# A change to a kernel

A Trainium2 kernel in raw Bass. Each change is traced through the code before it is run; then its result is given, and at the end why.

## The inputs

From the reference program:

~~~python
D_MODEL = 1024
BATCH = 1
SEQ = 256
DEPTH = 2
CHUNK = 64
Q_BLOCK = 128
N_EVEN = (DEPTH + 1) // 2
N_ODD = DEPTH // 2
DN_ALPHA = (2.0 * DEPTH) ** 0.25
DN_BETA = (8.0 * DEPTH) ** -0.25
LN_EPS = 1e-5
RMS_EPS = 1e-6
GLA_HEADS = 4
GLA_DK = 64
GLA_DV = 128
GLA_GATE_RANK = 16
GLA_TAU = 16.0
GLA_QK = GLA_HEADS * GLA_DK
GLA_V = GLA_HEADS * GLA_DV
GLA_SPLITS = (GLA_QK, GLA_QK, GLA_V, GLA_V, GLA_GATE_RANK)
GLA_IN = sum(GLA_SPLITS)
GLA_OFFSETS = tuple(int(o) for o in np.cumsum(GLA_SPLITS)[:-1])
RW_HEADS = 8
RW_N = 64
RW_W = RW_HEADS * RW_N
RW_DECAY_RANK = 64
RW_A_RANK = 64
RW_GATE_RANK = 160
RW_GN_EPS = 64e-5
RW_SPLITS = (RW_W, RW_W, RW_W, RW_DECAY_RANK, RW_A_RANK, RW_GATE_RANK)
RW_IN = sum(RW_SPLITS)
RW_OFFSETS = tuple(int(o) for o in np.cumsum(RW_SPLITS)[:-1])
EVEN_IN = GLA_IN + RW_IN
EVEN_MIX = GLA_V + RW_W
MLA_HEADS = 16
MLA_NOPE = 64
MLA_ROPE = 32
MLA_V = 64
MLA_Q_RANK = 768
MLA_KV_RANK = 256
MLA_MIX = MLA_HEADS * MLA_V
HEAD_DIM = 64
def setup_inputs(seed=0):
    out = dict(first_inputs(seed))
    for name, value in second_inputs(seed + 1).items():
        if name != "x":
            out[name + "_2"] = value
    return out
def setup_inputs(seed=0):
    import zlib
    import numpy as np
    out = dict(_drawn_inputs(seed))
    spreads = {}
    factors = {'gla_gate_w2': 3.734,
     'gla_gate_b': 8.0,
     'gla_norm_g': 8.0,
     'rwkv_w2': 3.457,
     'rwkv_a0': 7.562,
     'rwkv_k_k': 8.0,
     'rwkv_k_a': 8.0,
     'rwkv_r_k': 3.765,
     'rwkv_ln_g': 8.0,
     'rwkv_ln_b': 8.0,
     'mla_q_norm_g': 8.0,
     'mla_kv_norm_g': 8.0,
     'e_norm_2': 8.0,
     'e_qk_norm_2': 8.0,
     'e_sinks_2': 14.626,
     'e_mem_norm_2': 8.0,
     'o_norm_2': 7.483,
     'o_qk_norm_2': 8.0,
     'o_mem_norm_2': 8.0}
    for name, (base, spread) in spreads.items():
        noise = np.random.default_rng([zlib.crc32(name.encode()), seed]).standard_normal(out[name].shape)
        drawn = base * np.exp(spread * noise) if base else spread * noise
        out[name] = __import__('jax').numpy.asarray(drawn.astype(out[name].dtype))
    for name, factor in factors.items():
        out[name] = (out[name] * factor).astype(out[name].dtype)
    return out
~~~

## The kernel

This version passes the check below. Parts that the changes do not touch are left out, as marked.

~~~python
from contextlib import ExitStack
import numpy as np
import concourse.bass as bass
from concourse import mybir
F32 = mybir.dt.float32
F32R = mybir.dt.float32r
I32 = mybir.dt.int32
U32 = mybir.dt.uint32
ALU = mybir.AluOpType
ACT = mybir.ActivationFunctionType
AX = mybir.AxisListType.X
P = 128
S = 256
TOK = S // P
D = 1024
KD = D // P
ALPHA = (2.0 * 2) ** 0.25
FFN = 2816
KF = FFN // P
PIECE = 8 * 256
NRAW = 4
NHI = 3
# ... lines 23 to 28 left out
NL, NP_, NT_ = 3, 4, 2
# ... lines 30 to 34 left out
def build(nc, ctx, io, out):
    names = {}
    def sem(name):
        if name not in names:
            names[name] = ctx.enter_context(nc.semaphore(name))
        return names[name]
    used = [0]
    def sb(name, cols, shape=None, dt=F32):
        return ctx.enter_context(nc.sbuf_tensor(name, [P, cols], dt))
    def fm(ap, w=S):
        return ap.rearrange("p (t w) -> p t w", w=w)
    ARENA = 23296
    at_ = -(-nc.sbuf_base // 32) * 32
    arena = sb("arena", ARENA)
# ... lines 49 to 57 left out
    xres = fm(sb("xres", KD * S)[:, :])
    memn = fm(sb("memn", KD * S)[:, :])
    xn = fm(sb("xn", KD * S)[:, :])
    sq = fm(sb("sq", KD * S)[:, :])
    ident = sb("ident", P)
    ones = sb("ones", P)
# ... lines 64 to 71 left out
    prow = sq[:, 7, :]
    pcol = sb("pcol", 2 * P)
# ... lines 74 to 76 left out
    sinks = sb("sinks", 8)
    stat = sb("stat", 3 * S)
# ... lines 79 to 85 left out
    prm, row_loads, at = {}, [], [0]
    def rows(name, src, n, width=P, dup=False):
# ... lines 88 to 100 left out
    for nm in ("rwkv_w0", "rwkv_a0", "rwkv_k_k", "rwkv_k_a", "rwkv_r_k", "rwkv_ln_g", "rwkv_ln_b", "gla_gate_b",
               "gla_norm_g", "mla_q_norm_g", "mla_kv_norm_g", "e_norm_2", "e_mem_norm_2", "o_norm_2",
               "o_mem_norm_2"):
# ... lines 104 to 111 left out
    def col(name, i=0):
        return pcol[:, prm[name] + i:prm[name] + i + 1]
# ... lines 114 to 119 left out
    def plan(stage, n=1):
        for i in range(n):
            plan_at(stage, i)
    def bank(stage, i=0):
        return banks[where[stage, i][0]]
    def full_of(stage, i=0):
        b, turn = where[stage, i]
        return full[b], turn + 1
    def free_of(stage, i=0):
        b, turn = where[stage, i]
        return free[b], turn + 1
    pieces, splits, arrivals = [], [], [0] * NRAW
    def piece(w, kt, cols, done, split=True, k0=0):
# ... lines 133 to 141 left out
    def unit(stage, i, w, kt, cols, split=True):
        plan_at(stage, i)
# ... lines 144 to 153 stand in the diff
    for n, c in (("pr", 1552), ("pk", 2064), ("pv", 2576)):
# ... lines 155 to 177 left out
    for c in range(2):
        plan(f"w{c}", 2)
        plan(f"u{c}", 1)
        if c == 0:
            plan("g0", 1)
# ... lines 183 to 194 stand in the diff
        for j in range(NG):
# ... lines 196 to 220 stand in the diff
            plan_at("mv", 2 * half + t)
        piece(io["mla_w_kv_b"][0], 2, [(1024 * half, 1024 * half + 1024)], full_of("mv", 2 * half + 1), split=False)
# ... lines 223 to 241 left out
    cq = take(6 * S)
    ckv = take(2 * S)
    ky = take(S)
    rtmp = take(4 * S)
    tab = take(8 * S)
# ... lines 247 to 251 left out
    mla_end = cur[0]
# ... lines 253 to 260 stand in the diff
        "e": dict(w=io["e_w_in_2"][0], mem=io["e_w_mem_kv_2"][0], tiles=12,
# ... lines 262 to 276 left out
    hq = take(16 * S)
    hv = take(TOK * 768, 768)
    hmv = take(TOK * S)
    zg = take(8 * S)
# ... lines 281 to 304 left out
    SPEC["e"]["jobs"], SPEC["o"]["jobs"] = jobs_e, jobs_o
# ... lines 306 to 313 stand in the diff
                unit(f"{tag}h{nm}", u, sp_["w"], KD, c)
            plan(f"{tag}{late[0]}ss", late[1])
# ... lines 316 to 353 left out
    gqk = take(4 * S)
    gg = take(4 * S)
# ... lines 356 to 367 left out
    sgt = fm(arena[:, 2 * KF * S:2 * KF * S + 4 * S])
# ... lines 369 to 374 stand in the diff
    w_g2 = early[:, 768:1792].rearrange("p (t n) -> p t n", t=2)
    glr = early[:, 1792:2048]
    rotm = sb("rotm", 32)
    invf = sb("invf", 1)
    pos_i = tab.rearrange("p t w -> p (t w)")[:, 0:S].bitcast(I32)
    arrived = [sem(f"arrived{s}") for s in range(NRAW)]
    def normed(n):
        return sem("tile_ready"), (8, 16, 30, 38)[n]
    class Steps:
        def __init__(self, eng, own):
            self.eng, self.own, self.counts = eng, own, {}
        def __call__(self, ins, s=None, n=None, wait=True):
# ... lines 387 to 390 left out
            if wait:
                self.eng.wait_ge(s, n)
    block = ctx.enter_context(nc.Block())
    @block.sync
# ... lines 395 to 400 stand in the diff
            o = 0
            for a, b in p["cols"]:
                src = p["w"][p["k0"] * P:(p["k0"] + p["kt"]) * P, a:b].rearrange("(k p) n -> p k n", p=P)
                sp.dma_start(dst[:, :, o:o + b - a], src).then_inc(arrived[p["slot"]], 16)
                o += b - a
        for h in range(2):
            for i in (2 * h, 2 * h + 1):
                sp.wait_ge(*free_of("x_out", i))
            sp.dma_start(out[0].rearrange("(t p) n -> p t n", p=P)[:, :, 512 * h:512 * h + 512],
                         xout[:, :, 512 * h:512 * h + 512]).then_inc(sem("stored"), 16)
        sp.wait_ge(sem("stored"), 32)
# ... lines 412 to 430 stand in the diff
        step(nc.gpsimd.memset(ones64[64:128, 64:128], 1.0))
        for c, v in enumerate((1e-5, 1e-6, 64e-5, 1.0, 10 * float(np.log(2.0)), 0.0)):
            step(nc.gpsimd.memset(cb[:, c:c + 1], v))
        step(nc.gpsimd.memset(rp[:, :, 0:1], 0.0))
        step(nc.gpsimd.tensor_scalar(nident[:, :], ident[:, 0:16], -1.0, None, ALU.mult), sem("ones_ready"))
# ... lines 436 to 447 left out
        step(nc.gpsimd.affine_select(out=rv[:, 0], in_=rv[:, 0], compare_op=ALU.not_equal, fill=-1.0, base=-1,
                                     pattern=[[-2, 16]], channel_multiplier=1))
        step(nc.gpsimd.affine_select(out=rv[:, 1], in_=rv[:, 1], compare_op=ALU.not_equal, fill=1.0, base=0,
                                     pattern=[[-2, 16]], channel_multiplier=1))
        step(nc.gpsimd.memset(mask_b[:, :], 0.0))
        for c in (64, 3 * P - 64):
# ... lines 454 to 459 stand in the diff
            a = ones if m == 64 else same[2 * m]
            step(nc.gpsimd.tensor_tensor(cross[m][:, :], a[:, :], same[m][:, :], ALU.subtract))
        step(nc.gpsimd.memset(Lm, 0.0), sem("l_zero"))
        for a in (Xm, XTm):
            v = a.rearrange("p g (h j) -> p (g h) j", j=P)
            step(nc.gpsimd.tensor_copy(v, ident[:, :].unsqueeze(1).broadcast_to([P, 16, P])), sem("xx_ready"))
# ... lines 466 to 477 left out
        pool.wait_ge(*full_of("nxt64_3", 0))
# ... lines 479 to 484 left out
                     sem("y_split"))
# ... lines 486 to 495 stand in the diff
        step(nc.gpsimd.iota(dist_c[:, P:3 * P], pattern=[[-1, 2 * P]], base=P, channel_multiplier=1,
                            allow_small_or_imprecise_dtypes=True))
        step(nc.gpsimd.memset(mask_c, 0.0))
        for a, b, base in ((0, P, 0), (P, 3 * P, P)):
            step(nc.gpsimd.affine_select(out=dist_w[:, a:b], in_=dist_c[:, a:b], compare_op=ALU.is_ge, fill=BIG,
                                         base=P - 1 - base, pattern=[[1, b - a]], channel_multiplier=-1))
            for t, src, v in ((dist_w, dist_w, BIG), (dist_c, dist_c, BIG), (mask_c, mask_c, NEG)):
# ... lines 503 to 508 stand in the diff
    def _(pe):
        mm = nc.tensor.matmul
        def claim(stage, i=0):
            b, turn = where[stage, i]
            if turn:
                pe.wait_ge(free[b], turn)
            return banks[b]
        def close(ins, stage, i=0):
            ins.then_inc(full_of(stage, i)[0], 1)
        at_piece = [0]
        n_split, tiles_due = [0], []
        def operand(n):
            tiles_due.append(n_split[0])
            n_split[0] += n
        def weights():
            q = pieces[at_piece[0]]
            at_piece[0] += 1
            if q["split"] is None:
                pe.wait_ge(arrived[q["slot"]], q["here"])
                parts = [raw[q["slot"]]]
            else:
                pe.wait_ge(sem("low_done"), q["split"] + 1)
                parts = [whi[q["split"] % NHI], wlo[q["slot"]]]
            return [w[:, 0:q["kt"] * q["n"]].rearrange("p (k n) -> p k n", k=q["kt"]) for w in parts]
# ... lines 533 to 537 left out
        def gemm(stage, i, w, x, cols, rows=0, kt=KD):
            b = claim(stage, i)
            arriving = tiles_due.pop() if tiles_due else None
            for j, (a, z) in enumerate(cols):
                d = b[rows:rows + z - a, j * S:j * S + S]
                for k in range(kt):
                    if arriving is not None and j == 0:
                        pe.wait_ge(sem("x_split"), arriving + k + 1)
                    last = products(d, [lambda k, v=v: v[:, k, a:z] for v in w], x, k, k == 0, k == kt - 1)
            close(last, stage, i)
        TWO = [(0, P), (P, 2 * P)]
        def tokens(stage, i, x, w, kt=KD):
            b = claim(stage, i)
            for t in range(TOK):
                d = b[:, t * S:t * S + S]
                for k in range(kt):
                    xt = [lambda k, v=v: v(k)[:, t * P:t * P + P] for v in x]
                    last = products(d, xt, [lambda k, v=v: v[:, k, 0:S] for v in w], k, k == 0, k == kt - 1)
            close(last, stage, i)
        def small_gemm(stage, i, tiles, rhs, kt=1):
# ... lines 558 to 562 left out
        def transposes(stage, i, blocks):
            b = claim(stage, i)
            for j, src in enumerate(blocks):
                last = nc.tensor.transpose(b[:, j * P:j * P + P], src, ident[:, :])
            close(last, stage, i)
        def total(stage, i, src, mat, n=S):
            b = claim(stage, i)
            for k, t in enumerate(src):
                last = mm(b[:, 0:n], mat[:, :], t, start=(k == 0), stop=(k == len(src) - 1))
            close(last, stage, i)
        xr = [lambda k: xres[:, k, :]]
        xs = [lambda k: xh[:, k, :], lambda k: xl[:, k, :]]
        pe.wait_ge(sem("x_here"), 16)
# ... lines 576 to 593 stand in the diff
        small_gemm("gla_z", 0, [lambda k, j=j: w_gla[:, j * P:j * P + P] for j in range(2)], lambda k: glr[0:16, :])
# ... lines 595 to 742 left out
        for u in range(2):
            pe.wait_ge(*free_of("ry", u))
            total("rmean", u, [kk[:, 2 * u:2 * u + 2, :]], ones64, 512)
# ... lines 746 to 758 stand in the diff
                    pe.wait_ge(sem("lnsq_ready"), 4 * n + k // 2 + 1)
                last = mm(b[:, 0:S], ones[:, :], xn[:, k, :], start=(k == 0), stop=(k == KD - 1))
            close(last, f"{tag}_var")
        def ffn(i):
            operand(KD)
# ... lines 764 to 775 stand in the diff
                    if half:
# ... lines 777 to 803 stand in the diff
                     [(P * h, P * h + 64) for h in (2 * u, 2 * u + 1)], kt=2)
# ... lines 805 to 810 left out
        pe.wait_ge(*free_of("kpe"))
# ... lines 812 to 827 left out
        def attention(tag, jobs):
            n = len(jobs)
            for t in range(n + LO):
# ... lines 831 to 855 left out
                if t >= LO:
# ... lines 857 to 872 left out
                    else:
                        last.then_inc(sem("even_out"), 1)
# ... lines 875 to 878 left out
        for i in range(8):
# ... lines 880 to 887 stand in the diff
            for u in range(late[1]):
                ss[0] += 1
                pe.wait_ge(sem("headsq"), ss[0])
                s_ = 2 * ((ss[0] - 1) % 4)
                total(f"{tag}{late[0]}ss", u, [sq[:, s_:s_ + 2, :]], ones64, 512)
# ... lines 893 to 902 stand in the diff
                for u in range(len(cols)):
# ... lines 904 to 927 left out
    def _(act):
        step = Steps(act, sem("act_step"))
        A = nc.scalar.activation
        def frees(ins, stage, i=0, wait=True):
            s, n = free_of(stage, i)
            step(ins, s, n, wait)
        def evac(stage, i, dst, cols=512, func=ACT.Copy, scale=1.0, rows=slice(0, P)):
            act.wait_ge(*full_of(stage, i))
            src = bank(stage, i)[rows, 0:cols]
            if len(dst.shape) == 3:
                src = src.rearrange("p (a b) -> p a b", a=dst.shape[1])
            frees(A(dst, src, func, scale=scale), stage, i)
        def inv_sqrt(dst, src, scale, eps, stage=None, i=0, done=None, tmp=None):
            tmp = dst if tmp is None else tmp
            frees(A(tmp, src, ACT.Ln, bias=eps, scale=scale), stage, i)
            step(A(dst, tmp, ACT.Exp, scale=-0.5), done)
        at_split = [0]
        def ahead():
            q = splits[at_split[0]]
            at_split[0] += 1
            act.wait_ge(arrived[q["slot"]], q["here"])
            if q["split"] >= NHI:
                act.wait_ge(*splits[q["split"] - NHI]["done"])
            n = q["kt"] * q["n"]
            step(A(whi[q["split"] % NHI][:, 0:n], raw[q["slot"]][:, 0:n], ACT.Copy), sem("high_done"), wait=False)
        def high(k, src):
            step(A(xh[:, k, :], src, ACT.Copy), sem("xh_ready"), wait=False)
        at_tile = [0]
        def highs(tiles):
            for k, src in enumerate(tiles):
# ... lines 958 to 972 stand in the diff
        ahead()
# ... lines 974 to 976 left out
# ... lines 977 to 987 stand in the diff
        step(A(gcum, gcum, ACT.Ln, bias=ONE), sem("gln_ready"))
        for n, nm in enumerate("rkv"):
# ... lines 990 to 997 left out
        for v, dst, nm in ((0, sg, "rwkv_w0"), (2, av, "rwkv_a0")):
# ... lines 999 to 1022 left out
        step(A(e0, sg, ACT.Exp, scale=-KAPPA), sem("rexp_ready"))
        step(A(e1, dref, ACT.Exp, scale=-KAPPA), sem("rexp_ready"))
        step(A(ei, dref, ACT.Exp, scale=KAPPA), sem("rexp_ready"))
# ... lines 1026 to 1053 left out
        def norm(tag, n):
            act.wait_ge(*full_of(f"{tag}_mean"))
            frees(A(stat[:, 2 * S:3 * S], bank(f"{tag}_mean")[:, 0:S], ACT.Copy, scale=-1.0 / D), f"{tag}_mean")
            for h in range(4):
                act.wait_ge(sem("cent_ready"), 4 * n + h + 1)
                step(A(xn[:, 2 * h:2 * h + 2, :], sq[:, 2 * h:2 * h + 2, :], ACT.Square), sem("lnsq_ready"),
                     wait=False)
            act.wait_ge(*full_of(f"{tag}_var"))
            inv_sqrt(stat[:, 0:S], bank(f"{tag}_var")[:, 0:S], 1 / D, EPS_LN, f"{tag}_var", 0, sem("ln_rstd"))
            if n < 3:
                highs([xres[:, k, :] for k in range(KD)])
            else:
                at_tile[0] += KD
        def ffn(i):
            for j in range(NG):
                if j >= 2:
                    act.wait_ge(sem("hid_ready"), NG * i + j - 1)
                s_ = 2 * (j % 2)
# ... lines 1072 to 1082 stand in the diff
        for u in range(2):
# ... lines 1084 to 1087 left out
            ahead()
# ... lines 1089 to 1122 stand in the diff
            ahead()
        nmx, nev = [0], [0]
        def attention(tag, jobs):
            n = len(jobs)
            for t in range(n + LT):
                if t < n:
# ... lines 1129 to 1134 left out
                    src = bank(f"{tag}_s{t}") if mem else lg[:, t % NL]
# ... lines 1136 to 1154 left out
                        act.wait_ge(sem("even_out"), nev[0])
# ... lines 1156 to 1168 left out
        def square_pair(tag, nm, u, tile):
# ... lines 1170 to 1175 left out
            s_ = 2 * (p_ % 4)
            step(A(sq[:, s_:s_ + 2, :], hq[:, tile:tile + 2, :], ACT.Square), sem("headsq"))
        def rstd_pair(tag, nm, u):
            p_ = nh[1]
            nh[1] += 1
            act.wait_ge(*full_of(f"{tag}{nm}ss", u))
            if p_ >= 4:
                act.wait_ge(sem("hn_ready"), 2 * (p_ - 3))
            s_ = 2 * (p_ % 4)
            inv_sqrt(hrs[:, s_:s_ + 2, :], fm(bank(f"{tag}{nm}ss", u)[:, :]), 1 / 64.0, EPS_RMS,
# ... lines 1186 to 1197 stand in the diff
            for n in range(1 if tag == "e" else 3):
                ahead()
            evac(f"{tag}mk", 1, hmv.rearrange("p t w -> p (t w)"))
            square_pair(tag, "mk", 0, sp_["tiles"])
            late, tile = ("mk", 1), 0
# ... lines 1203 to 1229 left out
    def _(dve):
        step = Steps(dve, sem("dve_step"))
        V = nc.vector
        def frees(ins, stage, i=0, wait=True):
            s, n = free_of(stage, i)
            step(ins, s, n, wait)
        def full_bank(stage, i=0):
            dve.wait_ge(*full_of(stage, i))
            return bank(stage, i)
        def bc(ap, n):
            return ap.unsqueeze(1).broadcast_to([ap.shape[0], n, ap.shape[1]])
        def stt(out_, a, scalar, b, op0, op1):
            return V.scalar_tensor_tensor(out=out_, in0=a, scalar=scalar, in1=b, op0=op0, op1=op1)
        at_split, at_tile = [0], [0]
        def ahead():
            q = splits[at_split[0]]
            at_split[0] += 1
            dve.wait_ge(sem("high_done"), q["split"] + 1)
            n, s = q["kt"] * q["n"], q["slot"]
            h_ = whi[q["split"] % NHI][:, 0:n].bitcast(F32)
            step(V.tensor_tensor(wlo[s][:, 0:n], raw[s][:, 0:n], h_, ALU.subtract),
                 sem("low_done"), wait=False)
        def low(k, src):
# ... lines 1253 to 1268 stand in the diff
        dve.wait_ge(sem("gln_ready"), 1)
        step(stt(gb, gb, 0.0, gcum, ALU.min, ALU.subtract))
        dve.wait_ge(sem("ones_ready"), 1)
# ... lines 1272 to 1274 left out
        def mix(t0, n, done, rows=P):
# ... lines 1276 to 1284 left out
        for n, nm in enumerate("rkv"):
# ... lines 1286 to 1384 left out
        for nm, dst, mask, z in (("lak", Mm, supper, 1), ("lrb", Lm, upper, 2), ("lrk", GTm, upper, 3)):
# ... lines 1386 to 1413 left out
        def norm(tag, n):
            dve.wait_ge(*free_of(f"{tag}_mean"))
            for h in range(4):
                r_ = slice(2 * h, 2 * h + 2)
                step(V.tensor_tensor(sq[:, r_, :], xres[:, r_, :], bc(stat[:, 2 * S:3 * S], 2), ALU.add),
                     sem("cent_ready"), wait=False)
            dve.wait_ge(sem("ln_rstd"), n + 1)
            for k in range(KD):
                step(stt(sq[:, k, :], sq[:, k, :], col("ln_g", 8 * n + k), stat[:, 0:S], ALU.mult, ALU.mult))
                step(V.tensor_scalar(xres[:, k, :], sq[:, k, :], col("ln_b", 8 * n + k), None, ALU.add),
                     sem("tile_ready"), wait=(n == 3))
                if n < 3 and k:
# ... lines 1426 to 1433 stand in the diff
                s_, r_ = 2 * (j % 2), slice(2 * j, 2 * j + 2)
# ... lines 1435 to 1438 left out
                step(V.tensor_tensor(hid_l[:, r_, :], g_, hid_h[:, r_, :].bitcast(F32), ALU.subtract),
                     sem("hid_ready"), wait=False)
# ... lines 1441 to 1448 left out
        for k in range(KD):
            low(k, ya[:, k, :] if k < 4 else kk[:, k - 4, :])
# ... lines 1451 to 1491 stand in the diff
        def rope(stage, i, x, n, done):
# ... lines 1493 to 1497 left out
        rope("krot", 0, ky[64:96, 0:1, :], 1, sem("kpe_ready"))
# ... lines 1499 to 1501 left out
        dve.wait_ge(sem("sinks_here"), 16)
# ... lines 1503 to 1568 left out
        def norm_pairs(tag, nm, u, tile, sp_):
# ... lines 1570 to 1572 left out
            s_ = 2 * (p_ % 4)
            for k in range(2):
# ... lines 1575 to 1577 left out
                step(stt(hq[:, tile + k, :], hq[:, tile + k, :], g_, hrs[:, s_ + k, :], ALU.mult, ALU.mult),
# ... lines 1579 to 1589 stand in the diff
                     sem("tile_ready"), wait=False)
                if k:
                    low(k - 1, xn[:, k - 1, :])
# ... lines 1593 to 1598 stand in the diff
                for u in range(len(cols)):
# ... lines 1600 to 1635 left out
    arrays, io = {}, {}
# ... lines 1637 to 1639 left out
        io[name] = nc.dram_tensor(f"in_{name}", a.shape, _mybir.dt.from_np(a.dtype), kind="ExternalInput").ap()
    inv = _np.float32(10000.0) ** (-_np.arange(0, 32, 2, dtype=_np.float32) / _np.float32(32))
    arrays["in_inv_freq"] = _np.repeat(inv.astype(_np.float32), 2).reshape(32, 1)
    io["inv_freq"] = nc.dram_tensor("in_inv_freq", (32, 1), F32, kind="ExternalInput").ap()
# ... lines 1644 to 1647 left out
~~~

## The check

Each version is built for the chip and then run in the instruction-level simulator with its race detector on. The run must end, and the outputs must be finite and agree with the reference within bounds. A version can fail by a data race, a semaphore race, a deadlock, NaN or inf, wrong values, a read of memory that it has not written, or a refusal by the build. The simulator fills memory that was never written with NaN and refuses most reads of bytes that still belong to an earlier tile.

## Change 1, to the kernel above

~~~diff
--- before.py
+++ after.py
@@ -144,10 +144,10 @@
         piece(w, kt, cols, full_of(stage, i), split)
     w_even = io["even_w_in"][0]
     plan("x_in", 4)
+    for nm, c in (("gqk", 0), ("gv", 512), ("gg", 1024)):
+        for u in range(2):
+            unit(nm, u, w_even, KD, [(c + 256 * u, c + 256 * u + 256)])
     plan("prow", 1)
-    for nm, c in (("gqk", 0), ("gv", 512), ("gg", 1024)):
-        for u in range(2):
-            unit(nm, u, w_even, KD, [(c + 256 * u, c + 256 * u + 256)])
     unit("lora", 0, w_even, KD, [(3088, 3344)])
     unit("lora", 1, w_even, KD, [(3344, 3376), (1536, 1552)], split=False)
     plan("gla_z", 1)
@@ -183,12 +183,13 @@
     plan("ry", 2)
     plan("rmean", 2)
     plan("rvar", 2)
-    def plan_out(tag, w):
+    def plan_out(tag, w, ln=None):
         for u in range(4):
+            if u == 3 and ln:
+                plan(f"{ln}_mean")
             unit(f"{tag}_out", u, w, KD, [(256 * u, 256 * u + 256)])
-    def plan_ln(tag):
-        plan(f"{tag}_mean", 1)
-        plan(f"{tag}_var", 1)
+        if ln:
+            plan(f"{ln}_var")
     NG = FFN // 256
     def plan_ffn(i):
         gu = io["ffn_w_gate_up"][i]
@@ -196,25 +197,30 @@
             for u in range(2):
                 c = FFN * u + 256 * j
                 unit(f"gu{i}_{j}", u, gu, KD, [(c, c + 256)])
+        if i == 0:
+            plan("mem_in", 4)
         for n in range(KD):
+            if n == KD - 1:
+                plan(f"ln{2 * i + 1}_mean")
             plan(f"dn{i}_{n}", 1)
             for half in range(2):
                 done = full_of(f"dn{i}_{n}") if half else (sem("half_used"), KD * i + n + 1)
                 piece(io["ffn_w_down"][i], KF // 2, [(P * n, P * n + P)], done, k0=KF // 2 * half)
-        plan_ln(f"ln{2 * i + 1}")
-    plan_out("even", io["even_w_out"][0])
-    plan_ln("ln0")
+        if i == 0:
+            plan("mem_ms", 1)
+        plan(f"ln{2 * i + 1}_var")
+    plan_out("even", io["even_w_out"][0], "ln0")
     plan_ffn(0)
-    plan("mem_in", 4)
-    plan("mem_ms", 1)
     w_mla = io["mla_w_in"][0]
+    unit("ckv", 0, w_mla, KD, [(768, 1024)])
+    unit("kpe", 0, w_mla, KD, [(1024, 1056)], split=False)
     for u in range(3):
         unit("cq", u, w_mla, KD, [(256 * u, 256 * u + 256)])
-    unit("ckv", 0, w_mla, KD, [(768, 1024)])
-    unit("kpe", 0, w_mla, KD, [(1024, 1056)], split=False)
-    plan("cq_ms", 1)
-    plan("ckv_ms", 1)
+        if u == 1:
+            plan("ckv_ms", 1)
     for half in range(2):
+        if half:
+            plan("cq_ms", 1)
         for u in range(4):
             plan_at("kvn", 4 * half + u)
         for t in range(2):
@@ -253,8 +259,7 @@
     jobs2 = [dict(q=lambda qt, h=h: mq_t[0:96, h, qt * P:qt * P + P], k=lambda a, b, h=h: mk_t[0:96, h, a:b],
                   v=lambda kt, h=h: mv_t[:, kt, h * 64:h * 64 + 64], kind="mla", head=h) for h in range(16)]
     plan_att("m", jobs2)
-    plan_out("mla", io["mla_w_out"][0])
-    plan_ln("ln2")
+    plan_out("mla", io["mla_w_out"][0], "ln2")
     plan_ffn(1)
     assert mla_end <= ARENA
     SPEC = {
@@ -306,8 +311,9 @@
     for tag in "eo":
         sp_ = SPEC[tag]
         for u in range(2):
+            if u == (tag == "e"):
+                plan(f"{tag}_ms", 1)
             unit(f"{tag}mk", u, sp_["mem"], KD, [(256 * u, 256 * u + 256)], split=False)
-        plan(f"{tag}_ms", 1)
         late = ("mk", 1)
         for nm, cols in sp_["heads"]:
             for u, c in enumerate(cols):
@@ -369,6 +375,8 @@
     xout = arena[:, 0:2048].rearrange("p (t n) -> p t n", t=2)
     xtok = arena[:, mats_at:mats_at + 2048].rearrange("p (t n) -> p t n", t=2)
     mtok = arena[:, ARENA - 2048:ARENA].rearrange("p (t n) -> p t n", t=2)
+    msq = fm(arena[:, ARENA - 2048:ARENA])
+    hm = {"e": msq, "o": sq}
     early = memn.rearrange("p t w -> p (t w)")
     w_gla = early[0:16, 0:256]
     w_wa = early[:, 256:768]
@@ -395,6 +403,14 @@
     def _(sp):
         sp.dma_start(xtok, io["x"][0].rearrange("(t p) n -> p t n", p=P)).then_inc(sem("x_here"), 16)
         for n, p in enumerate(pieces):
+            if n == NRAW:
+                sp.wait_ge(sem("prow_zero"), 1)
+                for dst, src in row_loads:
+                    sp.dma_start(dst, src).then_inc(sem("prow_here"), 16)
+                for dst, src in ((w_gla, io["gla_gate_w2"][0]), (w_wa[0:64, :], io["rwkv_w2"][0]),
+                                 (w_wa[64:128, :], io["rwkv_a2"][0]), (w_g2[:, 0, :], io["rwkv_g2"][0, 0:P, :]),
+                                 (w_g2[0:32, 1, :], io["rwkv_g2"][0, P:160, :])):
+                    sp.dma_start(dst, src).then_inc(sem("loras_here"), 16)
             if n >= NRAW:
                 sp.wait_ge(*pieces[n - NRAW]["done"])
             dst = raw[p["slot"]][:, 0:p["kt"] * p["n"]].rearrange("p (k n) -> p k n", k=p["kt"])
@@ -412,19 +428,10 @@
     @block.gpsimd
     def _(pool):
         step = Steps(pool, sem("pool_step"))
-        step(nc.gpsimd.memset(prow, 0.0), sem("prow_zero"))
-        for dst, src in row_loads:
-            pool.dma_start(dst, src).then_inc(sem("prow_here"), 16)
-        pool.dma_start(w_gla, io["gla_gate_w2"][0]).then_inc(sem("loras_here"), 16)
-        pool.dma_start(w_wa[0:64, :], io["rwkv_w2"][0]).then_inc(sem("loras_here"), 16)
-        pool.dma_start(w_wa[64:128, :], io["rwkv_a2"][0]).then_inc(sem("loras_here"), 16)
-        pool.dma_start(w_g2[:, 0, :], io["rwkv_g2"][0, 0:P, :]).then_inc(sem("loras_here"), 16)
-        pool.dma_start(w_g2[0:32, 1, :], io["rwkv_g2"][0, P:160, :]).then_inc(sem("loras_here"), 16)
-        pool.dma_start(sinks[:, 0:6], io["e_sinks_2"][0].partition_broadcast(P)).then_inc(sem("sinks_here"), 16)
-        pool.dma_start(invf[64:96, :], io["inv_freq"]).then_inc(sem("invf_here"), 16)
         step(nc.gpsimd.memset(ident[:, :], 0.0))
         step(nc.gpsimd.affine_select(out=ident[:, :], in_=ident[:, :], compare_op=ALU.not_equal, fill=1.0, base=0,
                                      pattern=[[-1, P]], channel_multiplier=1), sem("ident_ready"))
+        step(nc.gpsimd.memset(prow, 0.0), sem("prow_zero"))
         step(nc.gpsimd.memset(ones[:, :], 1.0))
         step(nc.gpsimd.memset(ones64[:, :], 0.0))
         step(nc.gpsimd.memset(ones64[0:64, 0:64], 1.0))
@@ -454,6 +461,8 @@
             step(nc.gpsimd.affine_select(out=mask_b[:, c:c + 64], in_=mask_b[:, c:c + 64], compare_op=ALU.is_ge,
                                          fill=NEG, base=-64, pattern=[[0, 64]], channel_multiplier=1),
                  sem("masks_ready"))
+        pool.dma_start(sinks[:, 0:6], io["e_sinks_2"][0].partition_broadcast(P)).then_inc(sem("sinks_here"), 16)
+        pool.dma_start(invf[64:96, :], io["inv_freq"]).then_inc(sem("invf_here"), 16)
         pool.wait_ge(*free_of("gla_ms", 1))
         pool.wait_ge(sem("gla_done"), 1)
         for m in reversed(LEVELS):
@@ -486,10 +495,21 @@
         pool.wait_ge(*normed(0))
         pool.dma_start(pos_i[64:96, :], io["positions"][0].partition_broadcast(32)).then_inc(sem("pos_here"), 16)
         pool.dma_start(mtok, io["mem_2"][0].rearrange("(t p) n -> p t n", p=P)).then_inc(sem("mem_here"), 16)
+        for i in range(4):
+            pool.wait_ge(*free_of("mem_in", i))
+        step(nc.gpsimd.tensor_tensor(msq, memn, memn, ALU.mult), sem("memsq"))
+        pool.wait_ge(sem("mem_rs"), 1)
+        step(nc.gpsimd.tensor_tensor(memn, memn, stat[:, S:2 * S].unsqueeze(1).broadcast_to([P, KD, S]), ALU.mult))
+        def mem_gains(tag):
+            for k in range(KD):
+                step(nc.gpsimd.tensor_scalar(hm[tag][:, k, :], memn[:, k, :], col(SPEC[tag]["mnorm"], k), None,
+                                             ALU.mult), sem("hm_ready"))
         pool.wait_ge(sem("kpe_ready"), 1)
         step(nc.gpsimd.tensor_copy(mk_t[64:96, :, :], ky[64:96, 0, :].unsqueeze(1).broadcast_to([32, 16, S])),
              sem("kpe_spread"))
         split_y("m")
+        pool.wait_ge(*normed(2))
+        mem_gains("e")
         pool.wait_ge(*normed(3))
         step(nc.gpsimd.iota(dist_c[:, 0:P], pattern=[[-1, P]], base=0, channel_multiplier=1,
                             allow_small_or_imprecise_dtypes=True))
@@ -503,6 +523,8 @@
                 step(nc.gpsimd.affine_select(out=t[:, a:b], in_=src[:, a:b], compare_op=ALU.is_ge, fill=v,
                                              base=base, pattern=[[-1, b - a]], channel_multiplier=1))
         step(nc.gpsimd.memset(fcum, 0.0), sem("dist_ready"))
+        pool.wait_ge(*full_of("ehcss", 1))
+        mem_gains("o")
         split_y("e")
         split_y("o")
     @block.tensor
@@ -576,18 +598,18 @@
         pe.wait_ge(sem("ident_ready"), 1)
         for i in range(4):
             transposes("x_in", i, [xtok[:, t, (2 * i + j) * P:(2 * i + j + 1) * P] for j in range(2) for t in range(2)])
+        operand(KD)
+        for u in range(2):
+            gemm("gqk", u, weights(), xs, TWO)
+        for u in range(2):
+            tokens("gv", u, xs, weights())
+        for u in range(2):
+            gemm("gg", u, weights(), xs, TWO)
         pe.wait_ge(sem("prow_here"), 16 * len(row_loads))
         transposes("prow", 0, [prow[:, 0:P], prow[:, P:2 * P]])
+        gemm("lora", 0, weights(), xs, TWO)
         for i in range(4):
             pe.wait_ge(*free_of("x_in", i))
-        operand(KD)
-        for u in range(2):
-            gemm("gqk", u, weights(), xs, TWO)
-        for u in range(2):
-            tokens("gv", u, xs, weights())
-        for u in range(2):
-            gemm("gg", u, weights(), xs, TWO)
-        gemm("lora", 0, weights(), xs, TWO)
         gemm("lora", 1, weights(), xr, [(0, 32), (32, 48)])
         pe.wait_ge(sem("loras_here"), 16 * 5)
         pe.wait_ge(*free_of("lora", 1))
@@ -746,13 +768,23 @@
         for u in range(2):
             pe.wait_ge(sem("rsq_ready"), u + 1)
             total("rvar", u, [sq[:, 2 * u:2 * u + 2, :]], ones64, 512)
-        def out_proj(tag):
+        def mean_part(ln, tiles, *units_):
+            for s_ in units_:
+                pe.wait_ge(*free_of(*s_))
+            b = bank(f"{ln}_mean") if tiles[0] else claim(f"{ln}_mean")
+            for k in tiles:
+                last = mm(b[:, 0:S], ones[:, :], xres[:, k, :], start=(k == 0), stop=(k == KD - 1))
+            if tiles[-1] == KD - 1:
+                close(last, f"{ln}_mean")
+        def out_proj(tag, ln=None):
             for u in range(4):
+                if ln and u == 3:
+                    mean_part(ln, range(4), (f"{tag}_out", 0), (f"{tag}_out", 1))
                 gemm(f"{tag}_out", u, weights(), xs, TWO)
-        def norm(tag, n, before):
-            for stage, i in before:
-                pe.wait_ge(*free_of(stage, i))
-            total(f"{tag}_mean", 0, [xres[:, k, :] for k in range(KD)], ones)
+            if ln:
+                mean_part(ln, (4, 5), (f"{tag}_out", 2))
+                mean_part(ln, (6, 7), (f"{tag}_out", 3))
+        def norm(tag, n):
             b = claim(f"{tag}_var")
             for k in range(KD):
                 if k % 2 == 0:
@@ -764,12 +796,21 @@
             for j in range(NG):
                 for u in range(2):
                     gemm(f"gu{i}_{j}", u, weights(), xs, TWO)
-            pe.wait_ge(sem("hid_ready"), NG * (i + 1))
+            if i == 0:
+                pe.wait_ge(sem("mem_here"), 16)
+                for m in range(4):
+                    transposes("mem_in", m, [mtok[:, t, (2 * m + j) * P:(2 * m + j + 1) * P]
+                                             for j in range(2) for t in range(2)])
+            ln = f"ln{2 * i + 1}"
             for n in range(KD):
+                if n == KD - 1:
+                    mean_part(ln, range(6), *[(f"dn{i}_{m}", 0) for m in range(6)])
                 b = claim(f"dn{i}_{n}")
                 for half in range(2):
                     w = weights()
                     for k in range(KF // 2):
+                        if n == 0:
+                            pe.wait_ge(sem("hid_ready"), NG * i + (KF // 2 * half + k) // 2 + 1)
                         last = products(b[:, 0:S], [lambda k, v=v: v[:, k, :] for v in w],
                                         [lambda k, v=v: v[:, KF // 2 * half + k, :] for v in (hid_h, hid_l)], k,
                                         half == 0 and k == 0, half == 1 and k == KF // 2 - 1)
@@ -777,27 +818,29 @@
                         close(last, f"dn{i}_{n}")
                     else:
                         last.then_inc(sem("half_used"), 1)
-            norm(f"ln{2 * i + 1}", 2 * i + 1, [(f"dn{i}_{n}", 0) for n in range(KD)])
+            mean_part(ln, (6,), (f"dn{i}_6", 0))
+            mean_part(ln, (7,), (f"dn{i}_7", 0))
+            if i == 0:
+                pe.wait_ge(sem("memsq"), 1)
+                total("mem_ms", 0, [msq[:, k, :] for k in range(KD)], ones)
+            norm(ln, 2 * i + 1)
         operand(KD)
-        out_proj("even")
-        norm("ln0", 0, [("even_out", u) for u in range(4)])
+        out_proj("even", "ln0")
+        norm("ln0", 0)
         ffn(0)
-        pe.wait_ge(sem("mem_here"), 16)
-        for i in range(4):
-            transposes("mem_in", i, [mtok[:, t, (2 * i + j) * P:(2 * i + j + 1) * P] for j in range(2) for t in range(2)])
-        pe.wait_ge(sem("memsq"), 1)
-        total("mem_ms", 0, [sq[:, k, :] for k in range(KD)], ones)
         operand(KD)
+        gemm("ckv", 0, weights(), xs, TWO)
+        gemm("kpe", 0, weights(), xr, [(0, 32)], rows=64)
         for u in range(3):
             gemm("cq", u, weights(), xs, TWO)
-        gemm("ckv", 0, weights(), xs, TWO)
-        gemm("kpe", 0, weights(), xr, [(0, 32)], rows=64)
-        pe.wait_ge(sem("cqsq"), 3)
-        total("cq_ms", 0, [sq[:, k, :] for k in range(6)], ones)
-        pe.wait_ge(sem("ckvsq"), 1)
-        total("ckv_ms", 0, [sq[:, 6 + k, :] for k in range(2)], ones)
+            if u == 1:
+                pe.wait_ge(sem("ckvsq"), 1)
+                total("ckv_ms", 0, [sq[:, 6 + k, :] for k in range(2)], ones)
         pe.wait_ge(sem("ckv_ready"), 2)
         for half in range(2):
+            if half:
+                pe.wait_ge(sem("cqsq"), 3)
+                total("cq_ms", 0, [sq[:, k, :] for k in range(6)], ones)
             w = weights()
             for u in range(4):
                 gemm("kvn", 4 * half + u, w, [lambda k: ckv[:, k, :]],
@@ -880,8 +923,8 @@
             pe.wait_ge(*free_of("kvn", i))
         attention("m", jobs2)
         pe.wait_ge(sem("y_split"), 8)
-        out_proj("mla")
-        norm("ln2", 2, [("mla_out", u) for u in range(4)])
+        out_proj("mla", "ln2")
+        norm("ln2", 2)
         ffn(1)
         ss = [0]
         def head_sums(tag, late):
@@ -893,10 +936,15 @@
         for li, tag in enumerate("eo"):
             sp_ = SPEC[tag]
             pe.wait_ge(sem("hm_ready"), 8 * li + 8)
-            gemm(f"{tag}mk", 0, weights(), [lambda k: zg[:, k, :]], TWO)
-            tokens(f"{tag}mk", 1, [lambda k: zg[:, k, :]], weights())
-            pe.wait_ge(sem("xsq_ready"), li + 1)
-            total(f"{tag}_ms", 0, [sq[:, k, :] for k in range(KD)], ones)
+            for u in range(2):
+                if u == (tag == "e"):
+                    b = claim(f"{tag}_ms")
+                    for k in range(KD):
+                        pe.wait_ge(sem("xsq_ready"), 8 * li + k + 1)
+                        last = mm(b[:, 0:S], ones[:, :], xn[:, k, :], start=(k == 0), stop=(k == KD - 1))
+                    close(last, f"{tag}_ms")
+                (tokens if u else gemm)(f"{tag}mk", u, *((([lambda k: hm[tag][:, k, :]], weights()) if u else
+                                                          (weights(), [lambda k: hm[tag][:, k, :]], TWO))))
             late = ("mk", 1)
             operand(KD)
             for nm, cols in sp_["heads"]:
@@ -958,15 +1006,13 @@
                 at_tile[0] += 1
                 act.wait_ge(sem("tile_ready"), at_tile[0])
                 high(k, src)
-        act.wait_ge(sem("ones_ready"), 1)
         EPS_LN, EPS_RMS, EPS_GN, ONE, LN1024 = [cb[:, c:c + 1] for c in range(5)]
         for i in range(4):
-            evac("x_in", i, xres[:, 2 * i:2 * i + 2, :])
-            for k in (2 * i, 2 * i + 1):
-                high(k, xres[:, k, :])
+            act.wait_ge(*full_of("x_in", i))
+            for j in range(2):
+                high(2 * i + j, bank("x_in", i)[:, j * S:j * S + S])
         for n in range(NHI):
             ahead()
-        evac("prow", 0, pcol[:, :], cols=256)
         evac("gqk", 0, gqk[:, 0:2, :], scale=0.125)
         ahead()
         evac("gqk", 1, gqk[:, 2:4, :])
@@ -977,11 +1023,13 @@
         for u in range(2):
             evac("gg", u, gg[:, 2 * u:2 * u + 2, :], func=ACT.Silu)
             ahead()
+        evac("prow", 0, pcol[:, :], cols=256)
         evac("lora", 0, rp[:, 12:14, 1:257])
         ahead()
         act.wait_ge(*full_of("lora", 1))
         step(A(rp[0:32, 14, 1:257], bank("lora", 1)[0:32, 0:S], ACT.Copy))
         frees(A(glr[0:16, :], bank("lora", 1)[0:16, S:2 * S], ACT.Copy), "lora", 1)
+        act.wait_ge(sem("ones_ready"), 1)
         act.wait_ge(*free_of("gla_z"))
         step(A(gcum, gb, ACT.Abs))
         step(A(gcum, gcum, ACT.Exp, scale=-1.0))
@@ -1072,11 +1120,20 @@
                 evac(f"gu{i}_{j}", 0, sgt[:, s_:s_ + 2, :], func=ACT.Silu)
                 ahead()
                 ahead()
+            if i == 0:
+                for m in range(4):
+                    evac("mem_in", m, memn[:, 2 * m:2 * m + 2, :])
+                act.wait_ge(sem("ang_ready"), 2)
+                step(A(tab[64:96, 4, :], tab[64:96, 4, :], ACT.Sin), sem("trig_ready"))
+                step(A(tab[64:96, 5, :], tab[64:96, 5, :], ACT.Sin), sem("trig_ready"))
             for n in range(2 * KD - (1 if i == 0 else 3)):
                 ahead()
             norm(f"ln{2 * i + 1}", 2 * i + 1)
             for n in range(1 if i == 0 else 2):
                 ahead()
+            if i == 0:
+                act.wait_ge(*full_of("mem_ms"))
+                inv_sqrt(stat[:, S:2 * S], bank("mem_ms")[:, 0:S], 1 / D, EPS_RMS, "mem_ms", 0, sem("mem_rs"))
         act.wait_ge(sem("gla_done"), 1)
         for k in range(4):
             high(k, ya[:, k, :])
@@ -1089,34 +1146,27 @@
         norm("ln0", 0)
         ahead()
         ffn(0)
-        for i in range(4):
-            evac("mem_in", i, memn[:, 2 * i:2 * i + 2, :])
-        act.wait_ge(sem("ang_ready"), 2)
-        step(A(tab[64:96, 4, :], tab[64:96, 4, :], ACT.Sin), sem("trig_ready"))
-        step(A(tab[64:96, 5, :], tab[64:96, 5, :], ACT.Sin), sem("trig_ready"))
-        act.wait_ge(*normed(1))
-        step(A(sq, memn, ACT.Square), sem("memsq"))
-        act.wait_ge(*full_of("mem_ms"))
-        inv_sqrt(stat[:, S:2 * S], bank("mem_ms")[:, 0:S], 1 / D, EPS_RMS, "mem_ms", 0, sem("mem_rs"))
+        evac("ckv", 0, ckv)
+        step(A(sq[:, 6:8, :], ckv, ACT.Square), sem("ckvsq"))
+        ahead()
+        evac("kpe", 0, ky[64:96, 0, :], cols=S, rows=slice(64, 96))
         for u in range(3):
             evac("cq", u, cq[:, 2 * u:2 * u + 2, :])
-            if u == 0:
-                ahead()
             step(A(sq[:, 2 * u:2 * u + 2, :], cq[:, 2 * u:2 * u + 2, :], ACT.Square), sem("cqsq"))
-        evac("ckv", 0, ckv)
-        step(A(sq[:, 6:8, :], ckv, ACT.Square), sem("ckvsq"))
-        evac("kpe", 0, ky[64:96, 0, :], cols=S, rows=slice(64, 96))
-        act.wait_ge(*full_of("cq_ms"))
-        inv_sqrt(stat[:, 0:S], bank("cq_ms")[:, 0:S], 1 / 768.0, EPS_RMS, "cq_ms", 0, sem("cq_rs"))
-        act.wait_ge(*full_of("ckv_ms"))
-        inv_sqrt(stat[:, 2 * S:3 * S], bank("ckv_ms")[:, 0:S], 1 / 256.0, EPS_RMS, "ckv_ms", 0, sem("ckv_rs"))
-        highs([cq[:, k, :] for k in range(6)])
+            if u == 1:
+                act.wait_ge(*full_of("ckv_ms"))
+                inv_sqrt(stat[:, 2 * S:3 * S], bank("ckv_ms")[:, 0:S], 1 / 256.0, EPS_RMS, "ckv_ms", 0,
+                         sem("ckv_rs"))
         ahead()
         for half in range(2):
             for u in range(4 * half, 4 * half + 4):
                 evac("kvn", u, mk_t[0:64, 2 * u:2 * u + 2, :], rows=slice(0, 64))
             for t in range(2):
                 evac("mv", 2 * half + t, mv_t[:, t, half * 512:half * 512 + 512])
+            if half == 0:
+                act.wait_ge(*full_of("cq_ms"))
+                inv_sqrt(stat[:, 0:S], bank("cq_ms")[:, 0:S], 1 / 768.0, EPS_RMS, "cq_ms", 0, sem("cq_rs"))
+                highs([cq[:, k, :] for k in range(6)])
             ahead()
         for c in range(8):
             evac("q", c, mq_t[0:96, 2 * c:2 * c + 2, :], rows=slice(0, 96))
@@ -1186,12 +1236,12 @@
                      f"{tag}{nm}ss", u, sem("hrs_ready"))
         for li, tag in enumerate("eo"):
             sp_ = SPEC[tag]
-            if tag == "e":
-                act.wait_ge(*normed(3))
-            else:
-                for u in range(4):
-                    act.wait_ge(*free_of("e_out", u))
-            step(A(sq, xres, ACT.Square), sem("xsq_ready"))
+            for k in range(KD):
+                if tag == "e":
+                    act.wait_ge(sem("tile_ready"), normed(3)[1] - KD + k + 1)
+                elif k % 2 == 0:
+                    act.wait_ge(*free_of("e_out", k // 2))
+                step(A(xn[:, k, :], xres[:, k, :], ACT.Square), sem("xsq_ready"), wait=False)
             act.wait_ge(*full_of(f"{tag}_ms"))
             inv_sqrt(stat[:, 0:S], bank(f"{tag}_ms")[:, 0:S], 1 / D, EPS_RMS, f"{tag}_ms", 0, sem("x_rs"))
             highs([xn[:, k, :] for k in range(KD)])
@@ -1253,16 +1303,17 @@
             at_tile[0] += 1
             dve.wait_ge(sem("xh_ready"), at_tile[0])
             step(V.tensor_tensor(xl[:, k, :], src, xh[:, k, :].bitcast(F32), ALU.subtract), sem("x_split"), wait=False)
-        for k in range(KD):
-            low(k, xres[:, k, :])
-        for n in range(NHI):
+        for i in range(4):
+            b = bank("x_in", i)
+            for j in range(2):
+                low(2 * i + j, b[:, j * S:j * S + S])
+            frees(V.tensor_copy(xres[:, 2 * i:2 * i + 2, :], fm(b[:, :])), "x_in", i)
+        for n in range(NHI + 7):
             ahead()
         dve.wait_ge(*free_of("prow"))
         step(V.tensor_scalar(ka1[:, :], pcol[:, prm["rwkv_k_a"]:prm["rwkv_k_a"] + 4], -1.0, 1.0, ALU.mult, ALU.add))
         step(V.tensor_scalar(qg[:, 0:6], pcol[:, prm["e_qk"]:prm["e_qk"] + 6], 0.125, None, ALU.mult))
         step(V.tensor_scalar(qg[:, 6:10], pcol[:, prm["o_qk"]:prm["o_qk"] + 4], 0.125, None, ALU.mult))
-        for n in range(7):
-            ahead()
         b = full_bank("gla_z")
         step(V.tensor_scalar(gb[:, 0, :], b[:, 0:S], col("gla_gate_b", 0), None, ALU.add))
         frees(V.tensor_scalar(gb[:, 1, :], b[:, S:2 * S], col("gla_gate_b", 1), None, ALU.add), "gla_z")
@@ -1426,8 +1477,30 @@
                     low(k - 1, xres[:, k - 1, :])
             if n < 3:
                 low(KD - 1, xres[:, KD - 1, :])
+        T = lambda i: tab[64:96, i, :]
+        def angles():
+            dve.wait_ge(sem("pos_here"), 16)
+            step(V.tensor_copy(T(1), pos_i[64:96, :]))
+            dve.wait_ge(sem("invf_here"), 16)
+            step(V.tensor_scalar(T(1), T(1), invf[64:96, :], None, ALU.mult))
+            C1 = 6.28125
+            C2 = float(np.float32(np.floor((2 * np.pi - C1) * 2 ** 21) / 2 ** 21))
+            C3 = float(2 * np.pi - C1 - C2)
+            MAGIC = 1.5 * 2 ** 23
+            PI = float(np.nextafter(np.float32(np.pi), np.float32(0)))
+            for o, quarter in ((4, 0.0), (5, 0.25)):
+                step(V.tensor_scalar(T(2), T(1), float(1 / (2 * np.pi)), quarter, ALU.mult, ALU.add))
+                step(V.tensor_scalar(T(2), T(2), MAGIC, None, ALU.add))
+                step(V.tensor_scalar(T(2), T(2), MAGIC, None, ALU.subtract))
+                step(stt(T(3), T(2), -C1, T(1), ALU.mult, ALU.add))
+                step(stt(T(3), T(2), -C2, T(3), ALU.mult, ALU.add))
+                step(stt(T(3), T(2), -C3, T(3), ALU.mult, ALU.add))
+                step(V.tensor_scalar(T(3), T(3), float(quarter * 2 * np.pi), None, ALU.add))
+                step(V.tensor_scalar(T(o), T(3), PI, -PI, ALU.min, ALU.max), sem("ang_ready"))
         def ffn(i):
             for j in range(NG):
+                if i == 0 and j == NG // 2:
+                    angles()
                 dve.wait_ge(*free_of(f"gu{i}_{j}", 0))
                 ahead()
                 b = full_bank(f"gu{i}_{j}", 1)
@@ -1451,41 +1524,21 @@
         residual_out("even", ALPHA)
         norm("ln0", 0)
         ahead()
-        dve.wait_ge(sem("pos_here"), 16)
-        T = lambda i: tab[64:96, i, :]
-        step(V.tensor_copy(T(1), pos_i[64:96, :]))
-        dve.wait_ge(sem("invf_here"), 16)
-        step(V.tensor_scalar(T(1), T(1), invf[64:96, :], None, ALU.mult))
-        C1, C2, C3 = 6.28125, float(np.float32(2 * np.pi - 6.28125)), \
-            float(2 * np.pi - 6.28125 - np.float64(np.float32(2 * np.pi - 6.28125)))
-        C2a = float(np.float32(np.floor((2 * np.pi - 6.28125) * 2 ** 21) / 2 ** 21))
-        C2b = float(2 * np.pi - 6.28125 - C2a)
-        MAGIC = 1.5 * 2 ** 23
-        PI = float(np.nextafter(np.float32(np.pi), np.float32(0)))
-        for o, quarter in ((4, 0.0), (5, 0.25)):
-            step(V.tensor_scalar(T(2), T(1), float(1 / (2 * np.pi)), quarter, ALU.mult, ALU.add))
-            step(V.tensor_scalar(T(2), T(2), MAGIC, None, ALU.add))
-            step(V.tensor_scalar(T(2), T(2), MAGIC, None, ALU.subtract))
-            step(stt(T(3), T(2), -C1, T(1), ALU.mult, ALU.add))
-            step(stt(T(3), T(2), -C2a, T(3), ALU.mult, ALU.add))
-            step(stt(T(3), T(2), -C2b, T(3), ALU.mult, ALU.add))
-            step(V.tensor_scalar(T(3), T(3), float(quarter * 2 * np.pi), None, ALU.add))
-            step(V.tensor_scalar(T(o), T(3), PI, -PI, ALU.min, ALU.max), sem("ang_ready"))
         ffn(0)
-        dve.wait_ge(sem("mem_rs"), 1)
-        step(V.tensor_tensor(memn, memn, bc(stat[:, S:2 * S], KD), ALU.mult))
+        ahead()
         ahead()
         dve.wait_ge(sem("ckv_rs"), 1)
         for k in range(2):
             step(stt(ckv[:, k, :], ckv[:, k, :], col("mla_kv_norm_g", k), stat[:, 2 * S:3 * S], ALU.mult, ALU.mult),
                  sem("ckv_ready"))
+        dve.wait_ge(sem("cq_rs"), 1)
         for k in range(6):
             step(stt(cq[:, k, :], cq[:, k, :], col("mla_q_norm_g", k), stat[:, 0:S], ALU.mult, ALU.mult),
                  sem("tile_ready"), wait=False)
             if k:
                 low(k - 1, cq[:, k - 1, :])
         low(5, cq[:, 5, :])
-        for n in range(3):
+        for n in range(2):
             ahead()
         dve.wait_ge(sem("trig_ready"), 2)
         SIN, COS = T(4), T(5)
@@ -1579,11 +1632,9 @@
                      sem("hn_ready"))
         for li, tag in enumerate("eo"):
             sp_ = SPEC[tag]
-            for k in range(KD):
-                step(V.tensor_scalar(zg[:, k, :], memn[:, k, :], col(sp_["mnorm"], k), None, ALU.mult),
-                     sem("hm_ready"))
-            b = full_bank(f"{tag}mk", 0)
-            frees(V.tensor_copy(hq[:, sp_["tiles"]:sp_["tiles"] + 2, :], fm(b[:, :])), f"{tag}mk", 0)
+            if tag == "e":
+                b = full_bank(f"{tag}mk", 0)
+                frees(V.tensor_copy(hq[:, sp_["tiles"]:sp_["tiles"] + 2, :], fm(b[:, :])), f"{tag}mk", 0)
             dve.wait_ge(sem("x_rs"), li + 1)
             for k in range(KD):
                 step(stt(xn[:, k, :], xres[:, k, :], col(sp_["norm"], k), stat[:, 0:S], ALU.mult, ALU.mult),
@@ -1593,6 +1644,9 @@
             low(KD - 1, xn[:, KD - 1, :])
             for n in range(1 if tag == "e" else 3):
                 ahead()
+            if tag == "o":
+                b = full_bank(f"{tag}mk", 0)
+                frees(V.tensor_copy(hq[:, sp_["tiles"]:sp_["tiles"] + 2, :], fm(b[:, :])), f"{tag}mk", 0)
             late, tile = [("mk", 0, sp_["tiles"])], 0
             for nm, cols in sp_["heads"]:
                 now = []
~~~

### Trace

1. The hunks in order.
- Plan: `prow` moves behind the `gg` units. The mean stages move ahead of the last `_out` and `dn` units; `mem_in`, `mem_ms`, `ckv`, `kpe`, `cq_ms`, `ckv_ms` and `{tag}_ms` move.
- Arena: `msq` names the `mtok` bytes, 2048 columns. `hm` is `msq` for "e" and `sq` for "o".
- SP takes the parameter loads at `n == NRAW`; Pool zeroes `prow` after the identity and issues `sinks` and `invf` later.
- Pool takes the memory square, scale and gains.
- PE: `x_in`, split means, `hid_ready` per tile, memory transposes inside `ffn(0)`, `ckv` before `cq`, `{tag}_ms` on `xn`.
- ACT and DVE: `x_in` read from PSUM by both, `ones_ready` wait later, `angles()` in `ffn(0)`, `cq_rs` wait, split lookahead counts, per-tile squares.

2. Start. Pool zeroes `prow` and raises `prow_zero`; SP waits for it at piece 4, then issues the rows and five low-rank loads. PE waits `16 * len(row_loads)` and `16 * 5`, which matches. Before `prow_zero` Pool waits only for its own steps, so no cycle forms. The order `gqk`, `gv`, `gg`, `prow`, `lora` is the same on PE and in the plan.

3. `x_in`. PE fills four banks. ACT's `high(2 * i + j, bank(...))` raises `xh_ready`; DVE's `low` waits for that count, then `frees(V.tensor_copy(...))` releases the bank after both highs and lows. `lora` 1 reads `xres` only after `free_of("x_in", i)`. Each DVE subtraction has one PSUM input, which is legal.

4. Do ACT and DVE touch one bank together? After `high(0)` the semaphore is 1, and `low(0)` may read columns 0:256 of bank 0 while `high(1)` reads 256:512. The Trainium skill's PSUM page says that ScalarE and VectorE reads on one bank and quadrant collide even at disjoint columns. Nothing orders `low(0)` against `high(1)`, and the same holds at i = 3. No bytes are written by either, so it is not a write race, yet it is a genuine chip hazard. Whether the simulator models read against read is not settled by any printed line. This stays open as a risk.

5. The `ones_ready` wait now sits after the `gg` Silu. The printed ACT operands before it are Copy with a scale and Silu without an explicit bias; the named constants of `cb` are first used later, by `bias=ONE`. `cb` also has a sixth column, 0.0, which no printed line reads. If left-out lines make it the default bias, Silu would read it with only `ident_ready` and `prow_zero` behind it, both earlier than its memset. That line is left out, so this is a second open risk.

6. Early split counts. ACT makes 3 aheads, then one after each of `gqk`, `gg` and `lora` 0 as printed; `gv`'s lines are partly unseen, but 3 + 7 = 10 fits DVE's `NHI + 7`. DVE now waits for `prow` after those ten. ACT's tenth ahead follows `evac("lora", 0)` and needs no DVE work beyond earlier splits, so no cycle closes here.

7. Split means. `even`: at u = 3 PE claims `ln0_mean`, sums tiles 0..3 after `even_out` 0 and 1 are free, runs u = 3, then adds 4,5 and 6,7. `tiles[0]` is 0 only for the first part, so there is one claim, start at k = 0, stop at k = 7. The intervening gemm uses its own bank. In `ffn` the parts are 0..5 before `dn` 7, then 6, then 7. Plan order is the same, and each part waits for the stage whose release follows the residual.

8. `hid_ready` per tile: for `n == 0`, half 0, k = 0 waits 1; k = 10 waits 6; half 1, k = 10 gives 21 // 2 + 1 = 11 = NG. DVE raises it once for each two tiles, so the values fit, and later n follow in PE order.

9. Memory. PE transposes `mtok` after all `gu0`; ACT evacuates to `memn`; Pool waits for four `free_of("mem_in", i)` before writing `msq` over the same bytes. PE waits `memsq` before `mem_ms`; ACT then raises `mem_rs`, and Pool scales `memn`. Those waits form a chain without a loop: PE emits `mem_ms` before the variance, and ACT releases it after the norm. `stat[:, S:2 * S]` is separate from both norm slices. `angles()` at j = 5 raises `ang_ready` twice before ACT waits for 2 after the `gu` loop.

10. MLA lookahead: could DVE's new `cq_rs` wait starve `cq` 2? Let `ckv` be split T; then `cq` 0..2 are T+1..T+3. ACT makes 22 + 15 + 1 = 38 aheads in `ffn(0)`, equal to its 22 + 16 splits, which keeps a lead of three: T..T+2. Its ahead after `ckv` is T+3, whose `whi` slot needs only `ckv` full. The old DVE had one ahead before waiting `ckv_rs`, when all four units had to be split, so at least T..T+2 were done on leaving `ffn(0)`. The two new aheads cover T+3 and T+4. ACT emits T+4 after `cq` 2, and its raw piece needs `cq` 1 consumed. Neither needs `ckv_ready`. PE then proceeds through `cq` 2, kvn half 0 and `cq_ms`, and `cq_rs` arrives. The remaining two aheads match the two half loops. This suspected deadlock closes.

11. Second layer. `tile_ready` is 30 before ln3 and 38 after; ACT waits 31..38 for k = 0..7. `xsq_ready` reaches 8 and 16, matching PE's counts. For "e" the order is mk0, ms, mk1; for "o" ms, mk0, mk1; plan and PE agree, and DVE takes `mk` 0 before `x_rs` only for "e". DVE overwrites `xn` after `x_rs`, hence after the PE sum.

12. `hm["o"]` over `sq`: Pool waits `full_of("ehcss", 1)`, and ACT's first "o" square into `sq` follows `evac("omk", 1)`, after PE has read `sq`. That `ehcss` 1 is the last "e" sum depends on head lists left out. `hm["e"]` is written after `normed(2)`, while `hid` and `sgt` end at column 12288, below 21248. The later layout of `hq` and the distance tables is left out. Pool's operands are all SBUF, as they must be.

13. Weighing: the counts and stage orders close, including the likeliest deadlock, T+3 under `cq_rs`. The riskiest new access is `low(2 * i)` on a bank that `high(2 * i + 1)` still reads; bytes and release are closed by `frees(V.tensor_copy(...), "x_in", i)`, but the bank overlap is not. That and the unseen bias column would both be met as races. With no printed write conflict, the forecast leans to a pass with race as the main alternative.

Verdict before the run: it passes the check (chance of passing: 57 in 100).

### Result

The version failed with a data race.

~~~text
PsumBankConflict: PSUM bank conflict (core 0): DVE READ(bank0) and the earlier Activation READ(bank0) both use PSUM bank 0, partitions 0-31, and nothing orders them: the earlier instruction is Activation instruction #2 and engine DVE is only synchronized with Activation instructions through #1.
Prior Instruction I-9539 : ACT Activation out=[dt.float32r@xh_set+256:[[2048, 128], [1, 256]]] in=[dt.float32@bank0_set+256:[[512, 128], [1, 256]], 0, 1, 0] func=ActivationFunctionType.Copy  update:S[xh_ready]++1
Current Instruction I-11321 : DVE TensorTensor wait:S[xh_ready]>=1 out=[dt.float32r@xl_set:[[2048, 128], [1, 256]]] in=[dt.float32@bank0_set:[[512, 128], [1, 256]], dt.float32@xh_set:[[2048, 128], [1, 256]]] op=AluOpType.subtract  update:S[x_split]++1
~~~

## Trying a fix

Step 4 of the trace found this: Activation #2, `high(1)`, reads bank0 columns 256:512 while DVE's subtraction, waiting only `S[xh_ready]>=1`, reads bank0's first half. The repair must make DVE wait for both `high` reads of each bank, `2 * i + 2`.

~~~diff
--- before.py
+++ after.py
@@ -1306,4 +1306,5 @@
         for i in range(4):
             b = bank("x_in", i)
+            dve.wait_ge(sem("xh_ready"), 2 * i + 2)
             for j in range(2):
                 low(2 * i + j, b[:, j * S:j * S + S])
~~~

ACT's reads of bank i are exactly increments 2i+1 and 2i+2 of `xh_ready`, so DVE now enters the bank only after both, and PE reuses it only after DVE's copy. ACT needs nothing from DVE in this loop, so no cycle forms, and no increment is added. The check stopped very early, so a later fault may be hidden, chiefly in the arena layout around `msq` or `hm`, whose neighbours are left out. That uncertainty outweighs the patch's own risk. Chance of passing: 66 in 100.

The patched version passed the check.

The run bears the cause out: ordering DVE behind both ACT copies of each bank cures the conflict. The patched version was not run on a chip. The wait adds no more order than the bank rule asks; it gives up the overlap of `low(2 * i)` with `high(2 * i + 1)` and keeps the rest of the change. The fault in the arena that the forecast thought possible did not appear in the run.

## Why change 1 failed

The rule goes by bank and quadrant, not by bytes: the Trainium skill's PSUM page counts reads by ScalarE and VectorE, at disjoint columns too, as a collision. Before the change `evac("x_in", i, ...)` alone read the bank, while `high` and `low` read `xres` in SBUF. A run on a chip could go wrong, since the page measured overlapping reads as an error with mostly wrong data; whether these two overlap in time on a chip was not run.

The trace in hindsight. Step 4 reached the exact pair and the page's rule, then left it open because no printed line settled whether the simulator models read against read. The check lists a data race among the failures, and the page includes "reads against reads"; a failure by a data race was the forecast to make before the run. Step 13 then discounted it for lack of a "printed write conflict", a condition the rule does not have.

Step 3 closed the same operands as "legal" on the one-PSUM-input rule, which says nothing about two engines in one bank.

The second risk, step 5's later `ones_ready` wait, is still in the patched version, which passed; nothing printed shows it to be a fault.

To carry over. When a change lets two of TensorE, ScalarE and VectorE access the same PSUM bank and quadrant, check that every access of the one is ordered against every access of the other, reads and disjoint columns included, and not just against those to the tile being consumed.
